# A change to a kernel

A Trainium2 kernel in Tile. Each change is traced through the code before it is run; then its result is given, and at the end why.

## The inputs

From the reference program:

~~~python
D_MODEL = 1024
BATCH = 1
SEQ = 256
DEPTH = 2
HEAD_DIM = 64
ROPE_THETA = 10000.0
RET_HEADS = 4
RET_DK = 64
RET_DV = 64
RET_CHUNK = 128
SWA_Q_HEADS = 6
SWA_KV_HEADS = 2
SWA_WINDOW = 128
SWA_BLOCK = 128
MLA_HEADS = 6
MLA_Q_RANK = 384
MLA_KV_RANK = 256
MLA_NOPE = 64
MLA_ROPE = 32
MLA_V = 64
MLA_BLOCK = 128
RET_W = RET_HEADS * RET_DV
SWA_W = SWA_Q_HEADS * HEAD_DIM
MLA_W = MLA_HEADS * MLA_V
D_MIX = RET_W + SWA_W + MLA_W
IN_SIZES = (
    RET_HEADS * RET_DK,
    RET_HEADS * RET_DK,
    RET_W,
    RET_W,
    SWA_Q_HEADS * HEAD_DIM,
    SWA_KV_HEADS * HEAD_DIM,
    SWA_KV_HEADS * HEAD_DIM,
    MLA_Q_RANK,
    MLA_KV_RANK,
    MLA_ROPE,
)
IN_COLS = sum(IN_SIZES)
N_EXPERTS = 16
N_GROUPS = 4
EXPERTS_PER_GROUP = N_EXPERTS // N_GROUPS
TOP_K = 2
D_EXPERT = 256
DEEPNORM_ALPHA = (2 * DEPTH) ** 0.25
DEEPNORM_BETA = (8 * DEPTH) ** -0.25
LN_EPS = 1e-5
RMS_EPS = 1e-6
NEG_INF = -1e30
kernel_name = "hymba_style_ret_swa_mla_grouped_moe_deepnorm"
def setup_inputs(seed: int = 0) -> dict:
    key = jax.random.key(seed)
    ks = jax.random.split(key, 20)
    f32 = jnp.float32
    nrm = lambda k, shape, s: jax.random.normal(k, shape, f32) * s
    return {
        "x": nrm(ks[0], (BATCH, SEQ, D_MODEL), 1.0),
        "w_in": nrm(ks[1], (DEPTH, D_MODEL, IN_COLS), D_MODEL ** -0.5),
        "ret_gn_w": 1.0 + nrm(ks[2], (DEPTH, RET_W), 0.02),
        "swa_sinks": nrm(ks[3], (DEPTH, SWA_Q_HEADS), 0.5),
        "mla_q_norm_w": 1.0 + nrm(ks[4], (DEPTH, MLA_Q_RANK), 0.02),
        "mla_kv_norm_w": 1.0 + nrm(ks[5], (DEPTH, MLA_KV_RANK), 0.02),
        "mla_w_uq": nrm(ks[6], (DEPTH, MLA_Q_RANK, MLA_HEADS * (MLA_NOPE + MLA_ROPE)), MLA_Q_RANK ** -0.5),
        "mla_w_ukv": nrm(ks[7], (DEPTH, MLA_KV_RANK, MLA_HEADS * (MLA_NOPE + MLA_V)), MLA_KV_RANK ** -0.5),
        "w_out": nrm(ks[8], (DEPTH, D_MIX, D_MODEL), DEEPNORM_BETA * D_MIX ** -0.5),
        "ln1_g": 1.0 + nrm(ks[9], (DEPTH, D_MODEL), 0.02),
        "ln1_b": nrm(ks[10], (DEPTH, D_MODEL), 0.02),
        "router_w": nrm(ks[11], (D_MODEL, N_EXPERTS), D_MODEL ** -0.5),
        "router_bias": nrm(ks[12], (N_EXPERTS,), 0.01),
        "exp_w_gate_up": nrm(ks[13], (DEPTH, N_EXPERTS, D_MODEL, 2 * D_EXPERT), D_MODEL ** -0.5),
        "exp_w_down": nrm(ks[14], (DEPTH, N_EXPERTS, D_EXPERT, D_MODEL), DEEPNORM_BETA * D_EXPERT ** -0.5),
        "ln2_g": 1.0 + nrm(ks[15], (DEPTH, D_MODEL), 0.02),
        "ln2_b": nrm(ks[16], (DEPTH, D_MODEL), 0.02),
    }
def setup_inputs(seed=0):
    import zlib
    import numpy as np
    out = dict(_drawn_inputs(seed))
    spreads = {}
    factors = {'ret_gn_w': 8.0, 'swa_sinks': 8.0, 'mla_q_norm_w': 6.004, 'mla_kv_norm_w': 5.941}
    for name, (base, spread) in spreads.items():
        noise = np.random.default_rng([zlib.crc32(name.encode()), seed]).standard_normal(out[name].shape)
        drawn = base * np.exp(spread * noise) if base else spread * noise
        out[name] = __import__('jax').numpy.asarray(drawn.astype(out[name].dtype))
    for name, factor in factors.items():
        out[name] = (out[name] * factor).astype(out[name].dtype)
    return out
~~~

## The kernel

This version passes the check below.

~~~python
import math
from contextlib import ExitStack
import numpy as np
import concourse.bass as bass
import concourse.tile as tile
from concourse import mybir
from concourse._compat import with_exitstack
F32 = mybir.dt.float32
F32R = mybir.dt.float32r
BF = mybir.dt.bfloat16
I32 = mybir.dt.int32
AF = mybir.ActivationFunctionType
OP = mybir.AluOpType
AX = mybir.AxisListType
DEPTH, D, S, C = 2, 1024, 256, 2336
NE, F = 16, 256
ALPHA = (2 * DEPTH) ** 0.25
LN_EPS, RMS_EPS = 1e-5, 1e-6
NEG = -1e30
CAP = 32
BIG, PICK = 1e30, 2e30
MLA_SCALE = 96.0 ** -0.5
SWA_SCALE = 0.125
K_COSR, K_SINR, K_COSM, K_SINM = 0, 128, 256, 320
K_ID, K_CAUS, K_WIN, K_DEC, K_TRI, K_SLOT, K_RANK = 384, 512, 640, 896, 1920, 2048, 2080
K_N = 2112
def constants():
    f = np.float32
    out = np.zeros((128, K_N), f)
    def trig(d, oc, os):
        inv = f(10000.0) ** (-np.arange(0, d, 2, dtype=f) / f(d))
        for t in range(2):
            ang = (np.arange(128, dtype=f) + f(128 * t))[:, None] * inv.astype(f)[None, :]
            c, s = np.cos(ang).astype(f), np.sin(ang).astype(f)
            out[:, oc + t * d:oc + (t + 1) * d] = np.concatenate([c, c], 1)
            out[:, os + t * d:os + (t + 1) * d] = np.concatenate([-s, s], 1)
    trig(64, K_COSR, K_SINR)
    trig(32, K_COSM, K_SINM)
    i = np.arange(128)
    out[:, K_ID:K_ID + 128] = np.eye(128)
    out[:, K_CAUS:K_CAUS + 128] = np.where(i[None, :] <= i[:, None], 0, NEG)
    out[:, K_WIN:K_WIN + 128] = np.where(i[None, :] > i[:, None], 0, NEG)
    out[:, K_WIN + 128:K_WIN + 256] = out[:, K_CAUS:K_CAUS + 128]
    for h in range(4):
        lg = math.log(1.0 - 2.0 ** (-5.0 - h))
        rel = (i[None, :] - i[:, None]).astype(np.float64)
        o = K_DEC + 256 * h
        out[:, o:o + 128] = np.where(rel >= 0, np.exp(np.maximum(rel, 0) * lg), 0) * 0.125
        out[:, o + 128:o + 256] = np.exp((128 + rel) * lg) * 0.125
    out[:, K_TRI:K_TRI + 128] = (i[:, None] < i[None, :])
    out[:, K_SLOT:K_SLOT + 32] = np.arange(1, 33)
    out[:, K_RANK:K_RANK + 16] = BIG
    return out
class Arena:
    def __init__(self, n):
        self.segs = [[0, n, 0]]
        self.used = {}
        self.clock = 0
    def take(self, n, top=False):
        fit = [s for s in self.segs if s[1] >= n]
        if not fit:
            return None
        if top:
            s = max(fit, key=lambda s: s[0])
        else:
            low = [s for s in fit if s[0] < LOW]
            after = [s for s in low if s[0] >= self.clock]
            s = (after or low or fit)[0]
            self.clock = s[0] + n
        if top:
            off = s[0] + s[1] - n
        else:
            off = s[0]
            s[0] += n
        s[1] -= n
        if s[1] == 0:
            self.segs.remove(s)
        self.used[off] = n
        return off
    def give(self, off):
        n = self.used.pop(off)
        self.segs.append([off, n, 0])
        self.segs.sort()
        out = []
        for s in self.segs:
            if out and out[-1][0] + out[-1][1] == s[0]:
                out[-1][1] += s[1]
            else:
                out.append(s)
        self.segs = out
class Buf:
    def __init__(self, nc, base, arena, n, name, top=False):
        self.off = arena.take(n, top)
        assert self.off is not None, (name, n, arena.segs)
        self.nc, self.base, self.arena, self.n, self.name, self.t = nc, base, arena, n, name, {}
    def whole(self, dt):
        if dt not in self.t:
            w = 2 if dt == BF else 1
            h = self.nc.alloc_sbuf_tensor_at(self.name + {F32: "", F32R: "_r", BF: "_b"}[dt], [128, self.n * w], dt,
                                             offset=self.base + 4 * self.off)
            self.t[dt] = h.ap()
        return self.t[dt]
    @property
    def ap(self):
        return self.whole(F32)
    def v(self, a=0, b=None, *dims, r=False):
        p = self.whole(F32R if r else F32)[:, a:self.n if b is None else b]
        if len(dims) == 2:
            p = p.rearrange("p (a b) -> p a b", b=dims[1])
        elif len(dims) == 3:
            p = p.rearrange("p (a b c) -> p a b c", b=dims[1], c=dims[2])
        return p
    def part(self, a, b, dt):
        if (a, b, dt) not in self.t:
            h = self.nc.alloc_sbuf_tensor_at(f"{self.name}_{a}_{b}_{dt.name}", [128, b - a], dt,
                                             offset=self.base + 4 * (self.off + a))
            self.t[a, b, dt] = h.ap()
        return self.t[a, b, dt]
    def free(self):
        self.arena.give(self.off)
def f_(ap):
    return ap.bitcast(F32)
def dram(ap, off, dims):
    return bass.AP(tensor=ap.tensor, offset=ap.offset + off, ap=[list(d) for d in dims])
ARENA = 53200
UNIT = 4096
LOW = ARENA - 10 * UNIT
@with_exitstack
def hybrid_decoder_kernel(ctx: ExitStack, tc: tile.TileContext, x, w_in, ret_gn_w, swa_sinks,
                          mla_q_norm_w, mla_kv_norm_w, mla_w_uq, mla_w_ukv, w_out, ln1_g, ln1_b,
                          router_w, router_bias, exp_w_gate_up, exp_w_down, ln2_g, ln2_b, const, out,
                          probe=None):
    nc = tc.nc
    psum = ctx.enter_context(tc.tile_pool(name="ps", bufs=1, space=bass.MemoryType.PSUM))
    base = (nc.sbuf_base + 31) // 32 * 32
    nc.alloc_sbuf_tensor("slab", [128, ARENA], F32)
    P = psum.tile([128, 8, 512], F32, name="psum")
    arena = Arena(ARENA)
    nb = [0]
    def alloc(n, name, top=None):
        if top is None:
            top = n >= 4096
        nb[0] += 1
        return Buf(nc, base, arena, n, f"{name}_{nb[0]}", top)
    act, dve, pe, gp = nc.scalar, nc.vector, nc.tensor, nc.gpsimd
    def copy(e, o, i):
        if e is act:
            act.activation(o, i, AF.Copy)
        else:
            e.tensor_copy(o, i)
    hb = [None]
    Xb = alloc(2048, "x")
    X = Xb.v(0, None, 2, 1024)
    KB = alloc(K_N, "const")
    IDB = alloc(128, "ident")
    ident = IDB.ap
    nc.sync.dma_start(ident, const[:, K_ID:K_ID + 128])
    for t in range(2):
        nc.sync.dma_start(X[:, t], dram(x, 128 * t * D, [[D, 128], [1, D]]))
    def kc(o, n):
        return KB.v(o, o + n)
    def w_src(key):
        kind, l, i = key
        if kind == "in":
            c0, n = i
            return 8 * n, [(0, 8 * n, (8, n), dram(w_in, l * D * C + c0, [[C, 128], [128 * C, 8], [1, n]]))]
        if kind == "u":
            return 3264, [(0, 1728, (3, 576), dram(mla_w_uq, l * 384 * 576, [[576, 128], [128 * 576, 3], [1, 576]])),
                          (1728, 3264, (2, 768), dram(mla_w_ukv, l * 256 * 768, [[768, 128], [128 * 768, 2], [1, 768]]))]
        if kind == "out":
            return 4096, [(0, 4096, (4, 1024), dram(w_out, (l * D + 512 * i) * D, [[D, 128], [128 * D, 4], [1, D]]))]
        if kind == "gu":
            u, h = i
            o = (l * NE + 2 * u) * D * 2 * F + 512 * h * 2 * F
            return 4096, [(0, 4096, (2, 4, 512), dram(exp_w_gate_up, o, [[512, 128], [D * 512, 2], [128 * 512, 4], [1, 512]]))]
        o = (l * NE + 2 * i) * F * D
        return 4096, [(0, 4096, (2, 2, 1024), dram(exp_w_down, o, [[D, 128], [F * D, 2], [128 * D, 2], [1, D]]))]
    B3, B4, B2, B0, B1 = (1536, 512), (2048, 288), (1024, 512), (0, 512), (512, 512)
    stream = []
    for l in range(DEPTH):
        stream += [("in", l, B3), ("in", l, B4), ("u", l, 0), ("in", l, B2), ("in", l, B0), ("in", l, B1),
                   ("out", l, 0), ("out", l, 1)]
        for u in range(8):
            stream += [("gu", l, (u, 0)), ("gu", l, (u, 1)), ("dn", l, u)]
    stream.reverse()
    W = {}
    live = [0]
    limit = [2]
    def pump(n=None):
        if n is not None:
            limit[0] = n
        while stream and live[0] < limit[0] * UNIT:
            n, parts = w_src(stream[-1])
            key = stream.pop()
            b = alloc(UNIT, "w", True)
            live[0] += b.n
            for a, z, dims, src in parts:
                o = b.v(a, z, *dims)
                if key == ("in", 0, B3):
                    for k in range(0, 8, 2):
                        nc.sync.dma_start(o[:, k:k + 2], dram(src, 128 * C * k, [src.ap[0], [src.ap[1][0], 2], src.ap[2]]))
                elif len(dims) == 3:
                    for e in range(dims[0]):
                        nc.sync.dma_start(o[:, e], bass.AP(tensor=src.tensor, offset=src.offset + e * src.ap[1][0],
                                                           ap=[src.ap[0], src.ap[2], src.ap[3]]))
                else:
                    nc.sync.dma_start(o, src)
            W[key] = b
    def wfree(key):
        b = W.pop(key)
        live[0] -= b.n
        b.free()
        pump()
    W_need = lambda key: W[key]
    pump(2)
    nc.sync.dma_start(KB.ap, const)
    small = alloc(64, "small")
    rbias = small.v(0, 16)
    mhalf = small.v(16, 32)
    dve.memset(mhalf, -0.5)
    nc.scalar.dma_start(rbias, dram(router_bias, 0, [[0, 128], [1, NE]]))
    rwb = alloc(128, "router")
    rw = rwb.v(0, None, 8, 16)
    nc.scalar.dma_start(rw, dram(router_w, 0, [[NE, 128], [128 * NE, 8], [1, NE]]))
    par = alloc(64, "par")
    rows = alloc(1024, "rows")
    nrow = alloc(128, "nrow")
    gbA = alloc(2048, "gb")
    gnb = alloc(256, "gn")
    gnr = alloc(256, "gnr")
    hstep = [0]
    def hchunk(n):
        i = hstep[0] % 4
        hstep[0] += 1
        return hb[0].v(1024 * i, 1024 * i + n, r=True)
    trb = alloc(64, "tri")
    CM = alloc(256, "caus2")
    acc_i = [0]
    mis_i = [0]
    def acc():
        acc_i[0] += 1
        return (acc_i[0] - 1) % 4
    def mis():
        mis_i[0] += 1
        return 4 + (mis_i[0] - 1) % 4
    def transpose(o, i, n=128):
        pe.transpose(o, i, ident[:n, :n] if n != 128 else ident)
    def load_rows(l):
        for i, src in enumerate((ln1_g, ln1_b, ln2_g, ln2_b)):
            nc.scalar.dma_start(rows.ap[32 * i:32 * i + 1], dram(src, l * D, [[D, 1], [1, D]]))
        nc.scalar.dma_start(gnr.ap[0:1], dram(ret_gn_w, l * 256, [[256, 1], [1, 256]]))
    def norm_rows(i):
        for j in range(2):
            gp.partition_broadcast(gbA.v(1024 * j, 1024 * j + 1024), rows.ap[64 * i + 32 * j:64 * i + 32 * j + 1])
    st = alloc(384, "stats")
    st_i = [0]
    def stat(n):
        if st_i[0] + n > 384:
            st_i[0] = 0
        o = st_i[0]
        st_i[0] += n
        return st.v(o, o + n)
    def rstd(var, eps, n, scale=1.0):
        a, b = stat(n), stat(n)
        dve.tensor_scalar(a, var, scale, eps, op0=OP.mult, op1=OP.add)
        gp.tensor_tensor(b, a, mhalf[:, 0:n], op=OP.pow)
        return b
    lnst = alloc(24, "lnst").v(0, None, 2, 12)
    def ln_stats(t, j):
        dve.bn_stats(lnst[:, t, 6 * j:6 * j + 6], X[:, t, 512 * j:512 * j + 512])
    def layer_norm(t, gb):
        mv = stat(2)
        dve.bn_aggr(mv, lnst[:, t].rearrange("p (a b) -> p a b", b=6))
        rs = rstd(mv[:, 1:2], LN_EPS, 1)
        for j in range(2):
            z = X[:, t, 512 * j:512 * j + 512]
            dve.scalar_tensor_tensor(z, z, mv[:, 0:1], gb.v(512 * j, 512 * j + 512), op0=OP.subtract, op1=OP.mult)
            dve.scalar_tensor_tensor(z, z, rs, gb.v(1024 + 512 * j, 1536 + 512 * j), op0=OP.mult, op1=OP.add)
    def split_T(src_of, t, n_k, H, L, scale=None):
        tt = slice(128 * t, 128 * t + 128)
        for k0 in range(0, n_k, 4):
            m = min(4, n_k - k0)
            b = mis()
            for a in range(m):
                transpose(P[:, b, a * 128:a * 128 + 128], src_of(k0 + a))
            if scale is None:
                pv = P[:, b, :128 * m].rearrange("p (a b) -> p a b", b=128)
                act.activation(H[:, k0:k0 + m, tt], pv, AF.Copy)
                dve.tensor_sub(L[:, k0:k0 + m, tt], pv, f_(H[:, k0:k0 + m, tt]))
            else:
                for a in range(m):
                    pv = P[:, b, 128 * a:128 * a + 128]
                    sc = scale[:, k0 + a:k0 + a + 1]
                    act.activation(H[:, k0 + a, tt], pv, AF.Copy, scale=sc)
                    dve.scalar_tensor_tensor(L[:, k0 + a, tt], pv, sc, f_(H[:, k0 + a, tt]), op0=OP.mult, op1=OP.subtract)
    def split_w(b, o, n, h=None):
        h = hchunk(n) if h is None else h
        w, wl = b.v(o, o + n), b.part(o, o + n, F32R)
        act.activation(h, w, AF.Copy)
        dve.tensor_sub(wl, w, f_(h))
        return h, wl
    def mm3(o, xh, xl, wh, wl, first, last):
        pe.matmul(o, xh, wh, start=first, stop=False)
        pe.matmul(o, xh, wl, start=False, stop=False)
        pe.matmul(o, xl, wh, start=False, stop=last)
    def rope(o, i, cos, sin, nh, d):
        h = d // 2
        t2 = alloc(nh * d, "rope")
        tv = t2.v(0, None, nh, d)
        cb = cos[:, None, :].to_broadcast([128, nh, d])
        for s in range(2):
            dve.tensor_mul(tv[:, :, s * h:s * h + h], i[:, :, h - s * h:d - s * h],
                           sin[:, None, s * h:s * h + h].to_broadcast([128, nh, h]))
        dve.tensor_mul(o, i, cb)
        gp.tensor_tensor(o, o, tv, op=OP.add)
        t2.free()
    def mixers(l):
        hb[0] = alloc(4096, "h")
        XHL = alloc(4096, "xT")
        XH, XL = XHL.v(0, 2048, 8, 256, r=True), XHL.v(2048, 4096, 8, 256, r=True)
        for t in range(2):
            split_T(lambda k: X[:, t, 128 * k:128 * k + 128], t, 8, XH, XL)
        pump(5)
        gq, gkv, sink = par.v(0, 3), par.v(3, 5), par.v(8, 14)
        nc.scalar.dma_start(nrow.ap[0:3], dram(mla_q_norm_w, l * 384, [[128, 3], [1, 128]]))
        nc.scalar.dma_start(nrow.ap[3:5], dram(mla_kv_norm_w, l * 256, [[128, 2], [1, 128]]))
        b = mis()
        transpose(P[:, b, 0:5], nrow.ap[0:5], 5)
        copy(act, par.v(0, 5), P[:, b, 0:5])
        nc.scalar.dma_start(sink, dram(swa_sinks, l * 6, [[0, 128], [1, 6]]))
        sink8 = par.v(16, 22)
        gp.tensor_scalar(sink8, sink, 1.0 / SWA_SCALE, 1.0, op0=OP.mult, op1=OP.mult)
        load_rows(l)
        gp.partition_broadcast(gnb.ap, gnr.ap[0:1])
        norm_rows(0)
        def project(blk, evac):
            n = blk[1]
            b = W[("in", l, blk)]
            banks = [acc(), acc()]
            for k0 in range(0, 8, 2):
                h, lo = split_w(b, k0 * n, 2 * n)
                for k in (k0, k0 + 1):
                    wh, wl = (y[:, (k - k0) * n:(k - k0 + 1) * n] for y in (h, lo))
                    for t in range(2):
                        mm3(P[:, banks[t], :n], XH[:, k, 128 * t:128 * t + 128], XL[:, k, 128 * t:128 * t + 128],
                            wh, wl, k == 0, k == 7)
            for t in range(2):
                evac(t, P[:, banks[t], :n])
            wfree(("in", l, blk))
        def rms(t, p, n, dst):
            junk = alloc(n, "junk")
            ss = stat(1)
            act.activation(junk.ap, p, AF.Square, accum_out=ss)
            rs = rstd(ss, RMS_EPS, 1, 1.0 / n)
            act.activation(dst, p, AF.Copy, scale=rs)
            junk.free()
        SV = alloc(256, "sv")
        sv = SV.v(0, None, 2, 128)
        CQ = alloc(768, "cq")
        cq = CQ.v(0, None, 2, 384)
        CKV = alloc(512, "ckv")
        ckv = CKV.v(0, None, 2, 256)
        KPE = alloc(64, "kpe")
        kpe = KPE.v(0, None, 2, 32)
        def ev3(t, p):
            copy(dve, sv[:, t], p[:, 0:128])
            rms(t, p[:, 128:512], 384, cq[:, t])
        def ev4(t, p):
            rms(t, p[:, 0:256], 256, ckv[:, t])
            rope(kpe[:, t:t + 1], p[:, 256:288][:, None, :], kc(K_COSM + 32 * t, 32), kc(K_SINM + 32 * t, 32), 1, 32)
        project(B3, ev3)
        project(B4, ev4)
        CT = alloc(2560, "cT")
        cqH, cqL = CT.v(0, 768, 3, 256, r=True), CT.v(768, 1536, 3, 256, r=True)
        ckH, ckL = CT.v(1536, 2048, 2, 256, r=True), CT.v(2048, 2560, 2, 256, r=True)
        for t in range(2):
            split_T(lambda k: cq[:, t, 128 * k:128 * k + 128], t, 3, cqH, cqL, gq)
            split_T(lambda k: ckv[:, t, 128 * k:128 * k + 128], t, 2, ckH, ckL, gkv)
        CQ.free()
        CKV.free()
        SQK = alloc(1024, "sqk")
        sqk = SQK.v(0, None, 2, 512)
        project(B2, lambda t, p: copy(act if t else dve, sqk[:, t], p))
        wu = W[("u", l, 0)]
        Q = alloc(1152, "mq")
        q = Q.ap.rearrange("p (t h d) -> p t h d", t=2, h=6)
        K = alloc(1152, "mk")
        k_ = K.ap.rearrange("p (t h d) -> p t h d", t=2, h=6)
        V = alloc(768, "mv")
        v = V.ap.rearrange("p (t h d) -> p t h d", t=2, h=6)
        uqs = [split_w(wu, 576 * i, 576) for i in range(3)]
        for t in range(2):
            for hf in range(2):
                b = mis()
                for i in range(3):
                    mm3(P[:, b, :288], cqH[:, i, 128 * t:128 * t + 128], cqL[:, i, 128 * t:128 * t + 128],
                        uqs[i][0][:, 288 * hf:288 * hf + 288], uqs[i][1][:, 288 * hf:288 * hf + 288], i == 0, i == 2)
                pv = P[:, b, :288].rearrange("p (h d) -> p h d", d=96)
                act.activation(q[:, t, 3 * hf:3 * hf + 3, 0:64], pv[:, :, 0:64], AF.Copy)
                rope(q[:, t, 3 * hf:3 * hf + 3, 64:96], pv[:, :, 64:96], kc(K_COSM + 32 * t, 32),
                     kc(K_SINM + 32 * t, 32), 3, 32)
        uks = [split_w(wu, 1728 + 768 * i, 768) for i in range(2)]
        for t in range(2):
            for hf in range(2):
                b = mis()
                for i in range(2):
                    mm3(P[:, b, :384], ckH[:, i, 128 * t:128 * t + 128], ckL[:, i, 128 * t:128 * t + 128],
                        uks[i][0][:, 384 * hf:384 * hf + 384], uks[i][1][:, 384 * hf:384 * hf + 384], i == 0, i == 1)
                pv = P[:, b, :384].rearrange("p (h d) -> p h d", d=128)
                act.activation(k_[:, t, 3 * hf:3 * hf + 3, 0:64], pv[:, :, 0:64], AF.Copy)
                dve.tensor_copy(v[:, t, 3 * hf:3 * hf + 3, :], pv[:, :, 64:128])
            gp.tensor_copy(k_[:, t, :, 64:96], kpe[:, t][:, None, :].to_broadcast([128, 6, 32]))
        CT.free()
        wfree(("u", l, 0))
        KPE.free()
        QT = alloc(1536, "qT")
        qT = QT.v(0, None, 6, 256)
        KT = alloc(1536, "kT")
        kT = KT.v(0, None, 6, 256)
        for h0 in range(0, 6, 2):
            for src, dst, e in ((q, qT, act), (k_, kT, dve)):
                b = mis()
                for a in range(2):
                    for t in range(2):
                        transpose(P[:96, b, (2 * a + t) * 128:(2 * a + t + 1) * 128], src[:, t, h0 + a])
                copy(e, dst[:96, h0:h0 + 2], P[:96, b].rearrange("p (a b) -> p a b", b=256))
        Q.free()
        K.free()
        MIX = alloc(4096, "mixT")
        mH, mL = MIX.v(0, 2048, 8, 256, r=True), MIX.v(2048, 4096, 8, 256, r=True)
        def attend(kcix, s0, s1, banks, mask1, scale, vof, snk=None):
            sb = [alloc(384, "p0"), alloc(384, "p1")]
            pts = [alloc(384, "pt0"), alloc(384, "pt1")]
            mx, nb, sm, rc, es = (stat(4) for _ in range(5))
            part = ((0, 128), (128, 384))
            for u in range(2):
                init = -3.0e38 if snk is None else sink8[:, snk + u:snk + u + 1]
                for t, (a, z) in enumerate(part):
                    c = 2 * u + t
                    dve.tensor_tensor_reduce(out=sb[u].v(a, z), in0=(s0, s1)[t][u],
                                             in1=mask1 if t else kc(K_CAUS, 128), scale=1.0, scalar=init,
                                             op0=OP.add, op1=OP.max, accum_out=mx[:, c:c + 1])
                dve.tensor_scalar(nb[:, 2 * u:2 * u + 2], mx[:, 2 * u:2 * u + 2], -scale, None, op0=OP.mult)
                for t, (a, z) in enumerate(part):
                    c = 2 * u + t
                    act.activation(sb[u].v(a, z), sb[u].v(a, z), AF.Exp, bias=nb[:, c:c + 1], scale=scale,
                                   accum_out=sm[:, c:c + 1])
            if snk is not None:
                dve.tensor_tensor(es.rearrange("p (u t) -> p u t", t=2), nb.rearrange("p (u t) -> p u t", t=2),
                                  sink[:, snk:snk + 2][:, :, None].to_broadcast([128, 2, 2]), op=OP.add)
                act.activation(es, es, AF.Exp)
                dve.tensor_add(sm, sm, es)
            dve.reciprocal(rc, sm)
            for u in range(2):
                for t, (a, z) in enumerate(part):
                    dve.tensor_scalar(sb[u].v(a, z), sb[u].v(a, z), rc[:, 2 * u + t:2 * u + t + 1], None, op0=OP.mult)
                for i in range(3):
                    transpose(P[:, banks[u], 128 * i:128 * i + 128], sb[u].v(128 * i, 128 * i + 128))
                copy(act if u else dve, pts[u].ap, P[:, banks[u], :384])
            b = banks[0]
            for u in range(2):
                pe.matmul(P[64 * u:64 * u + 64, b, 0:256], vof(u, 0), pts[u].v(0, 256), start=True, stop=False,
                          skip_group_check=True)
            for u in range(2):
                pe.matmul(P[64 * u:64 * u + 64, b, 128:256], vof(u, 1), pts[u].v(256, 384), start=False, stop=True,
                          skip_group_check=True)
            act.activation(mH[:, kcix], P[:, b, 0:256], AF.Copy)
            dve.tensor_sub(mL[:, kcix], P[:, b, 0:256], f_(mH[:, kcix]))
            for x_ in sb + pts:
                x_.free()
        def latent(pr):
            banks = [mis(), mis()]
            for u in range(2):
                h, b = 2 * pr + u, banks[u]
                pe.matmul(P[:, b, 0:128], qT[:96, h, 0:128], kT[:96, h, 0:128], start=True, stop=True)
                pe.matmul(P[:, b, 128:384], qT[:96, h, 128:256], kT[:96, h, :], start=True, stop=True)
            attend(5 + pr, [P[:, b, 0:128] for b in banks], [P[:, b, 128:384] for b in banks], banks, CM.ap, MLA_SCALE,
                   lambda u, t: v[:, t, 2 * pr + u, :])
        def window(pr):
            banks = [mis(), mis()]
            kvs = [(2 * pr + u) // 3 for u in range(2)]
            for t in range(2):
                n = 128 * (t + 1)
                kk = kvv[:, 2 * kvs[0]:2 * kvs[0] + 2, 0:n] if kvs[0] == kvs[1] else kvv[:, 0:4:3, 0:n]
                pe.matmul(P[:, banks[t], 0:2 * n], sqT[:, pr, 128 * t:128 * t + 128], kk, start=True, stop=True)
            attend(2 + pr, [P[:, banks[0], 128 * u:128 * u + 128] for u in range(2)],
                   [P[:, banks[1], 256 * u:256 * u + 256] for u in range(2)], banks, kc(K_WIN, 256), SWA_SCALE,
                   lambda u, t: sv[:, t, 64 * kvs[u]:64 * kvs[u] + 64], 2 * pr)
        for pr in range(3):
            latent(pr)
        V.free()
        QT.free()
        KT.free()
        pump(6)
        RQK = alloc(1024, "rqk")
        rqk = RQK.v(0, None, 2, 512)
        def ev0(t, p):
            rope(rqk[:, t].rearrange("p (h d) -> p h d", d=64), p.rearrange("p (h d) -> p h d", d=64),
                 kc(K_COSR + 64 * t, 64), kc(K_SINR + 64 * t, 64), 8, 64)
        project(B0, ev0)
        SQT = alloc(768, "sqT")
        sqT = SQT.v(0, None, 3, 256)
        b = mis()
        for a in range(2):
            for t in range(2):
                transpose(P[:, b, (2 * a + t) * 128:(2 * a + t + 1) * 128], sqk[:, t, 128 * a:128 * a + 128])
        copy(act, sqT[:, 0:2], P[:, b].rearrange("p (a b) -> p a b", b=256))
        b = mis()
        for a in range(2):
            for t in range(2):
                transpose(P[:, b, (2 * a + t) * 128:(2 * a + t + 1) * 128], sqk[:, t, 256 + 128 * a:384 + 128 * a])
        copy(dve, sqT[:, 2], P[:, b, 0:256])
        kvar = alloc(1024, "kvar")
        gp.memset(kvar.ap, 0.0)
        kvv = kvar.v(0, None, 4, 256)
        for kv in range(2):
            for u in range(2):
                copy(act if u else dve, kvv[64 * u:64 * u + 64, 2 * kv + u], P[64 * kv:64 * kv + 64, b, 256:512])
        SQK.free()
        for pr in range(3):
            window(pr)
        kvar.free()
        SV.free()
        SQT.free()
        RV = alloc(512, "rv")
        rv = RV.v(0, None, 2, 256)
        RG = alloc(512, "rg")
        rg = RG.v(0, None, 2, 256)
        def ev1(t, p):
            copy(act, rv[:, t], p[:, 0:256])
            th = alloc(256, "tanh")
            act.activation(th.ap, p[:, 256:512], AF.Tanh, scale=0.5)
            dve.scalar_tensor_tensor(th.ap, th.ap, 1.0, p[:, 256:512], op0=OP.add, op1=OP.mult)
            dve.scalar_tensor_tensor(rg[:, t], th.ap, 0.5, gnb.ap, op0=OP.mult, op1=OP.mult)
            th.free()
        project(B1, ev1)
        XHL.free()
        RKT = alloc(512, "rkT")
        rkT = RKT.v(0, None, 2, 256)
        qvar = alloc(1024, "qvar")
        gp.memset(qvar.ap, 0.0)
        qvv = qvar.v(0, None, 2, 512)
        for pr in range(2):
            b = mis()
            for a, c0 in ((0, 128 * pr), (1, 256 + 128 * pr)):
                for t in range(2):
                    transpose(P[:, b, (2 * a + t) * 128:(2 * a + t + 1) * 128], rqk[:, t, c0:c0 + 128])
            copy(act, rkT[:, pr], P[:, b, 256:512])
            for u in range(2):
                copy(dve if u else act, qvv[64 * u:64 * u + 64, pr, 256 * u:256 * u + 256], P[64 * u:64 * u + 64, b, 0:256])
        RQK.free()
        RO = alloc(512, "ro")
        ro = RO.v(0, None, 2, 256)
        ATs = []
        for pr in range(2):
            AT = alloc(768, "AT")
            ATs.append(AT)
            b0, b1 = mis(), mis()
            pe.matmul(P[:, b0, :], rkT[:, pr, 0:128], qvv[:, pr], start=True, stop=True)
            pe.matmul(P[:, b1, 0:256], rkT[:, pr, 128:256],
                      qvv[:, pr].rearrange("p (u i) -> p u i", u=2)[:, :, 128:256], start=True, stop=True)
            dve.tensor_mul(AT.v(0, 512), P[:, b0, :], kc(K_DEC + 512 * pr, 512))
            dve.tensor_mul(AT.v(512, 768, 2, 128), P[:, b1, 0:256].rearrange("p (u i) -> p u i", u=2),
                           kc(K_DEC + 512 * pr, 512).rearrange("p (u i) -> p u i", u=2)[:, :, 0:128])
        for t in range(2):
            b = mis()
            for h in range(4):
                at0, at1 = ATs[h // 2].v(0, 512), ATs[h // 2].v(512, 768, 2, 128)
                u = h % 2
                o = P[:, b, 64 * h:64 * h + 64]
                pe.matmul(o, at0[:, 256 * u + 128 * t:256 * u + 128 * t + 128], rv[:, 0, 64 * h:64 * h + 64],
                          start=True, stop=t == 0)
                if t:
                    pe.matmul(o, at1[:, u], rv[:, 1, 64 * h:64 * h + 64], start=False, stop=True)
            mv = stat(8).rearrange("p (u a) -> p u a", a=2)
            for h in range(4):
                bs = stat(6)
                dve.bn_stats(bs, P[:, b, 64 * h:64 * h + 64])
                dve.bn_aggr(mv[:, h], bs)
            rs = rstd(mv[:, :, 1], LN_EPS, 4)
            o3, g3 = (y.rearrange("p (h d) -> p h d", d=64) for y in (ro[:, t], rg[:, t]))
            dve.tensor_tensor(o3, P[:, b, 0:256].rearrange("p (h d) -> p h d", d=64),
                              mv[:, :, 0:1].to_broadcast([128, 4, 64]), op=OP.subtract)
            gp.tensor_tensor(g3, g3, rs[:, :, None].to_broadcast([128, 4, 64]), op=OP.mult)
            dve.tensor_mul(ro[:, t], ro[:, t], rg[:, t])
            b = mis()
            for pr in range(2):
                transpose(P[:, b, 128 * pr:128 * pr + 128], ro[:, t, 128 * pr:128 * pr + 128])
            pv = P[:, b, 0:256].rearrange("p (a b) -> p a b", b=128)
            act.activation(mH[:, 0:2, 128 * t:128 * t + 128], pv, AF.Copy)
            dve.tensor_sub(mL[:, 0:2, 128 * t:128 * t + 128], pv, f_(mH[:, 0:2, 128 * t:128 * t + 128]))
        for x_ in ATs + [RV, RG, RKT, RO, qvar]:
            x_.free()
        R = Routing(l)
        order = (5, 6, 7, 2, 3, 4, 0, 1)
        for j in range(2):
            hs = {}
            for k in order:
                h = hb[0].v(512 * k, 512 * k + 512, r=True)
                hs[k] = split_w(W[("out", l, k // 4)], 1024 * (k % 4) + 512 * j, 512, h)
            for t in range(2):
                bk = 2 * t + j
                for k in order:
                    mm3(P[:, bk, :], mH[:, k, 128 * t:128 * t + 128], mL[:, k, 128 * t:128 * t + 128],
                        hs[k][0], hs[k][1], k == order[0], k == order[-1])
                z = X[:, t, 512 * j:512 * j + 512]
                dve.scalar_tensor_tensor(z, z, ALPHA, P[:, bk, :], op0=OP.mult, op1=OP.add)
                ln_stats(t, j)
                if j:
                    layer_norm(t, gbA)
                    R.route(t)
        pump(0)
        hb[0].free()
        wfree(("out", l, 0))
        wfree(("out", l, 1))
        MIX.free()
        return R
    def mask_init():
        gp.memset(CM.v(0, 128), 0.0)
        gp.tensor_copy(CM.v(128, 256), kc(K_CAUS, 128))
    mask_init()
    class Routing:
        def __init__(self, l):
            self.l = l
            arena.clock = 0
            self.SX = alloc(80, "route2")
            self.GT = alloc(1024, "gt")
            self.gt = self.GT.v(0, None, 2, 512, r=True)
            self.X1T = alloc(2048, "x1T")
            self.x1T = self.X1T.v(0, None, 8, 256)
            self.OHb = alloc(1024, "oh")
            self.oh = self.OHb.v(0, None, 2, 512, r=True)
            self.OHG = alloc(1024, "ohg")
            self.ohg = self.OHG.v(0, None, 2, 512)
            self.SM = alloc(640, "route")
            self.gex = self.SX.v(0, 32, 2, 16)
            self.qs = self.SX.v(32, 64)
            self.gs = self.SX.v(64, 72, 2, 4)
            self.gsp = self.SX.v(72, 80)
        def route(self, t):
            x1T, oh, ohg, gt = self.x1T, self.oh, self.ohg, self.gt
            tt = slice(128 * t, 128 * t + 128)
            m = self.SM.v(320 * t, 320 * t + 320)
            for g in range(2):
                b = mis()
                for a in range(4):
                    transpose(P[:, b, 128 * a:128 * a + 128], X[:, t, 128 * (4 * g + a):128 * (4 * g + a) + 128])
                copy(act if g else dve, x1T[:, 4 * g:4 * g + 4, tt], P[:, b].rearrange("p (a b) -> p a b", b=128))
            b = mis()
            for k in range(8):
                pe.matmul(P[:16, b, 0:128], rw[:, k], x1T[:, k, tt], start=k == 0, stop=k == 7)
            lt = m[:16, 0:128]
            copy(act, lt, P[:16, b, 0:128])
            b = mis()
            transpose(P[:, b, 0:16], lt, 16)
            sc, bi = m[:, 128:144], m[:, 144:160]
            act.activation(sc, P[:, b, 0:16], AF.Sigmoid)
            dve.tensor_add(bi, sc, rbias)
            b4 = bi.rearrange("p (g a) -> p g a", a=4)
            rev = bass.AP(tensor=b4.tensor, offset=b4.offset + 3, ap=[list(b4.ap[0]), [4, 4], [-1, 2]])
            pr6 = m[:, 160:184].rearrange("p (g a) -> p g a", a=6)
            dve.tensor_add(pr6[:, :, 0:2], b4[:, :, 0:2], b4[:, :, 2:4])
            dve.tensor_add(pr6[:, :, 2:4], b4[:, :, 0:4:2], b4[:, :, 1:4:2])
            dve.tensor_add(pr6[:, :, 4:6], b4[:, :, 0:2], rev)
            gv, mb = m[:, 184:196], m[:, 196:220]
            gp.tensor_copy(gv[:, 4:12], kc(K_RANK, 8))
            gp.tensor_copy(mb[:, 16:24], kc(K_RANK, 8))
            dve.tensor_reduce(gv[:, 0:4], pr6, axis=AX.X, op=OP.max)
            t8 = m[:, 220:228]
            dve.max(t8, gv[:, 0:11])
            dve.match_replace(gv[:, 0:11], t8, gv[:, 0:11], PICK)
            dve.tensor_scalar(gv[:, 0:4], gv[:, 0:4], PICK, -BIG, op0=OP.is_lt, op1=OP.mult)
            dve.tensor_tensor(mb[:, 0:16].rearrange("p (g a) -> p g a", a=4), b4,
                              gv[:, 0:4][:, :, None].to_broadcast([128, 4, 4]), op=OP.add)
            u8 = m[:, 228:236]
            dve.max(u8, mb[:, 0:22])
            dve.match_replace(mb[:, 0:22], u8, mb[:, 0:22], PICK)
            mk = self.SM.whole(BF)[:, 2 * (320 * t + 240):2 * (320 * t + 240) + 16]
            dve.tensor_scalar(mk, mb[:, 0:16], PICK, None, op0=OP.is_equal)
            b = mis()
            pe.matmul(P[:, b, 0:16], trib, mk, start=True, stop=True)
            q = self.qs[:, 16 * t:16 * t + 16]
            dve.scalar_tensor_tensor(q, P[:, b, 0:16], 1.0, mk, op0=OP.add, op1=OP.mult)
            dve.tensor_tensor(oh[:, t].rearrange("p (e s) -> p e s", s=CAP),
                              q[:, :, None].to_broadcast([128, 16, CAP]),
                              kc(K_SLOT, CAP)[:, None, :].to_broadcast([128, 16, CAP]), op=OP.is_equal)
            ssum = stat(1)
            gate = m[:, 256:272]
            dve.scalar_tensor_tensor(gate, sc, 1.0, mk, op0=OP.mult, op1=OP.mult, accum_out=ssum)
            dve.reciprocal(ssum, ssum)
            dve.tensor_scalar(gate, gate, ssum, None, op0=OP.mult)
            dve.scalar_tensor_tensor(self.gex[:, t], q, float(CAP), gate, op0=OP.is_gt, op1=OP.mult)
            gp.tensor_tensor(ohg[:, t].rearrange("p (e s) -> p e s", s=CAP),
                             f_(oh[:, t]).rearrange("p (e s) -> p e s", s=CAP),
                             gate[:, :, None].to_broadcast([128, 16, CAP]), op=OP.mult)
        def gather(self, t):
            act.activation(self.x1[0][:, t], X[:, t], AF.Copy)
            dve.tensor_sub(self.x1[1][:, t], X[:, t], f_(self.x1[0][:, t]))
            gp.tensor_scalar(X[:, t], X[:, t], ALPHA, 1.0, op0=OP.mult, op1=OP.mult)
            for k in range(8):
                b = every()
                for i in range(2):
                    pe.matmul(P[:, b, :], self.x1[i][:, t, 128 * k:128 * k + 128], self.oh[:, t], start=i == 0, stop=i == 1)
                copy(act if k % 2 else dve, self.xg[k // 4][:, k % 4, :, t, :], P[:, b].rearrange("p (e s) -> p e s", s=CAP))
    ev_i = [0]
    def every():
        ev_i[0] += 1
        return (ev_i[0] - 1) % 8
    def experts(R):
        l = R.l
        norm_rows(1)
        R.XHL = alloc(4096, "x1HL")
        R.x1 = [R.XHL.v(0, 2048, 2, 1024, r=True), R.XHL.v(2048, 4096, 2, 1024, r=True)]
        XG = [alloc(4096, "xg0"), alloc(4096, "xg1")]
        R.xg = [y.ap.rearrange("p (k e t s) -> p k e t s", k=4, e=16, t=2) for y in XG]
        xg, gt, ohg = R.xg, R.gt, R.ohg
        pump(6)
        qm, qmx = stat(1), stat(1)
        dve.tensor_reduce(qm, R.qs, axis=AX.X, op=OP.max)
        b = every()
        transpose(P[0:1, b, 0:128], qm)
        dve.tensor_reduce(qmx[0:1], P[0:1, b, 0:128], axis=AX.X, op=OP.max)
        qi = stat(1).bitcast(I32)
        dve.tensor_copy(qi[0:1], qmx[0:1])
        for t in range(2):
            R.gather(t)
        for t in range(2):
            b = every()
            for g in range(4):
                transpose(P[:, b, 128 * g:128 * g + 128], ohg[:, t, 128 * g:128 * g + 128])
            dve.tensor_reduce(R.gs[:, t], P[:, b].rearrange("p (g i) -> p g i", i=128), axis=AX.X, op=OP.add)
            dve.tensor_scalar(gt[:, t], P[:, b], 0.0, None, op0=OP.is_gt)
        for par_ in range(2):
            for ei in range(2):
                for t in range(2):
                    qd, so = 64 * ei + 32 * t, 32 * (2 * par_ + ei)
                    act.activation(R.gsp[qd:qd + 32, par_:8:2], R.gs[so:so + 32, t], AF.Copy, scale=0.5)
        R.XHL.free()
        R.SM.free()
        R.OHb.free()
        R.OHG.free()
        ovf = nc.values_load(qi[0:1, 0:1])
        with tc.If(ovf > CAP):
            overflow(l, R.x1T, R.gex)
        R.X1T.free()
        pump(7)
        for u in range(8):
            g, pb = u // 2, u % 2
            bk = 4 + u % 2
            for hf in range(2):
                w = W[("gu", l, (u, hf))].v(0, None, 2, 4, 512)
                for k in range(4):
                    for e in range(2):
                        pe.matmul(P[64 * e:64 * e + 64, bk, :], xg[hf][:, k, 2 * u + e].rearrange("p t s -> p (t s)"),
                                  w[:, e, k], start=hf == 0 and k == 0, stop=hf == 1 and k == 3, skip_group_check=True)
                wfree(("gu", l, (u, hf)))
            TH = alloc(256, "th")
            dst = alloc(256, "a")
            act.activation(TH.ap, P[:, bk, 0:256], AF.Tanh, scale=0.5)
            dve.scalar_tensor_tensor(TH.ap, TH.ap, 1.0, P[:, bk, 0:256], op0=OP.add, op1=OP.mult)
            dve.scalar_tensor_tensor(dst.ap, TH.ap, R.gsp[:, u:u + 1], P[:, bk, 256:512], op0=OP.mult, op1=OP.mult)
            TH.free()
            for f in range(2):
                transpose(P[:, bk, 128 * f:128 * f + 128], dst.v(128 * f, 128 * f + 128))
            dst.free()
            AT = alloc(256, "aT")
            copy(act, AT.ap, P[:, bk, 0:256])
            w = W[("dn", l, u)].v(0, None, 2, 2, 1024)
            if pb == 0:
                YE = alloc(4096, "ye")
                yH, yL = YE.v(0, 2048, 2, 1024, r=True), YE.v(2048, 4096, 2, 1024, r=True)
            for j in range(2):
                for f in range(2):
                    for e in range(2):
                        pe.matmul(P[64 * e:64 * e + 64, 6 + j, :], AT.v(128 * f + 64 * e, 128 * f + 64 * e + 64),
                                  w[:, e, f, 512 * j:512 * j + 512], start=f == 0, stop=f == 1, skip_group_check=True)
                for t in range(2):
                    for ei in range(2):
                        so, qd = 64 * ei + 32 * t, 32 * (2 * pb + ei)
                        pv = P[so:so + 32, 6 + j, :]
                        jj = slice(512 * j, 512 * j + 512)
                        act.activation(yH[qd:qd + 32, t, jj], pv, AF.Copy)
                        dve.tensor_sub(yL[qd:qd + 32, t, jj], pv, f_(yH[qd:qd + 32, t, jj]))
            wfree(("dn", l, u))
            AT.free()
            if pb == 1:
                for t in range(2):
                    for j in range(2):
                        for i, y in enumerate((yH, yL)):
                            pe.matmul(P[:, 2 * t + j, :], gt[:, t, 128 * g:128 * g + 128],
                                      y[:, t, 512 * j:512 * j + 512], start=g == 0 and i == 0,
                                      stop=g == 3 and i == 1, skip_group_check=True)
                YE.free()
        for t in range(2):
            for j in range(2):
                z = X[:, t, 512 * j:512 * j + 512]
                dve.tensor_add(z, z, P[:, 2 * t + j, :])
                ln_stats(t, j)
            layer_norm(t, gbA)
        for bf in (R.GT, R.SX, *XG):
            bf.free()
        acc_i[0] = 0
    def overflow(l, x1T, gex):
        wt = [alloc(512, "ow0"), alloc(512, "ow1")]
        wd = alloc(1024, "owd")
        th, a_, at = alloc(256, "oth"), alloc(256, "oa"), alloc(256, "oat")
        for e in range(NE):
            for t in range(2):
                for k in range(8):
                    w = wt[k % 2].ap
                    nc.sync.dma_start(w, dram(exp_w_gate_up, ((l * NE + e) * D + 128 * k) * 512, [[512, 128], [1, 512]]))
                    pe.matmul(P[:, 4, :], x1T[:, k, 128 * t:128 * t + 128], w, start=k == 0, stop=k == 7)
                act.activation(th.ap, P[:, 4, 0:256], AF.Tanh, scale=0.5)
                dve.scalar_tensor_tensor(th.ap, th.ap, 1.0, P[:, 4, 0:256], op0=OP.add, op1=OP.mult)
                dve.scalar_tensor_tensor(a_.ap, th.ap, 0.5, P[:, 4, 256:512], op0=OP.mult, op1=OP.mult)
                dve.tensor_scalar(a_.ap, a_.ap, gex[:, t, e:e + 1], None, op0=OP.mult)
                for f in range(2):
                    transpose(P[:, 5, 128 * f:128 * f + 128], a_.v(128 * f, 128 * f + 128))
                copy(act, at.ap, P[:, 5, 0:256])
                for f in range(2):
                    nc.sync.dma_start(wd.ap, dram(exp_w_down, ((l * NE + e) * F + 128 * f) * D, [[D, 128], [1, D]]))
                    for j in range(2):
                        pe.matmul(P[:, 6 + j, :], at.v(128 * f, 128 * f + 128), wd.v(512 * j, 512 * j + 512),
                                  start=f == 0, stop=f == 1)
                for j in range(2):
                    z = X[:, t, 512 * j:512 * j + 512]
                    dve.tensor_add(z, z, P[:, 6 + j, :])
        for b in wt + [wd, th, a_, at]:
            b.free()
    trib = trb.whole(BF)
    dve.tensor_copy(trib, kc(K_TRI, 128))
    for l in range(DEPTH):
        R = mixers(l)
        if probe is not None and probe(tc, nc, l, "mix", X, out):
            return
        experts(R)
        if probe is not None and probe(tc, nc, l, "moe", X, out):
            return
    for t in range(2):
        nc.sync.dma_start(dram(out, 128 * t * D, [[D, 128], [1, D]]), X[:, t])
_INS = ["x", "w_in", "ret_gn_w", "swa_sinks", "mla_q_norm_w", "mla_kv_norm_w", "mla_w_uq", "mla_w_ukv", "w_out",
        "ln1_g", "ln1_b", "router_w", "router_bias", "exp_w_gate_up", "exp_w_down", "ln2_g", "ln2_b"]
def kernel(**inputs):
    import concourse.bacc as _bacc
    from concourse.bass_utils import run_bass_kernel_spmd as _run
    nc = _bacc.Bacc("TRN2", target_bir_lowering=False, num_devices=1)
    arrays, args = {}, []
    for name in _INS:
        a = np.ascontiguousarray(inputs[name])
        arrays[f"in_{name}_dram"] = a
        args.append(nc.dram_tensor(f"in_{name}_dram", a.shape, mybir.dt.from_np(a.dtype), kind="ExternalInput").ap())
    arrays["in_const_dram"] = constants()
    args.append(nc.dram_tensor("in_const_dram", (128, K_N), F32, kind="ExternalInput").ap())
    o = nc.dram_tensor("out_0_dram", (1, S, D), F32, kind="ExternalOutput").ap()
    with tile.TileContext(nc) as tc:
        hybrid_decoder_kernel(tc, *args, o)
    r = _run(nc, [arrays], core_ids=[0])
    return r.results[0]["out_0_dram"]
~~~

## The check

Each version is built for the chip and then run in the instruction-level simulator with its race detector on. The run must end, and the outputs must be finite and agree with the reference within bounds. A version can fail by a data race, a semaphore race, a deadlock, NaN or inf, wrong values, a read of memory that it has not written, or a refusal by the build. The simulator fills memory that was never written with NaN and refuses most reads of bytes that still belong to an earlier tile. Tile gives a tile its slot at its first write; tiles of one tag take their slots in the order in which the code first writes them, while other ready work may be reordered; a deadlock over slots is found when the kernel is built.

## Change 1, to the kernel above

~~~diff
--- before.py
+++ after.py
@@ -163,19 +163,26 @@
         kind, l, i = key
         if kind == "in":
             c0, n = i
-            return 8 * n, [(0, 8 * n, (8, n), dram(w_in, l * D * C + c0, [[C, 128], [128 * C, 8], [1, n]]))]
+            return [(2 * n * c, 2 * n * c + 2 * n, (2, n),
+                     dram(w_in, (l * D + 256 * c) * C + c0, [[C, 128], [128 * C, 2], [1, n]])) for c in range(4)]
         if kind == "u":
-            return 3264, [(0, 1728, (3, 576), dram(mla_w_uq, l * 384 * 576, [[576, 128], [128 * 576, 3], [1, 576]])),
-                          (1728, 3264, (2, 768), dram(mla_w_ukv, l * 256 * 768, [[768, 128], [128 * 768, 2], [1, 768]]))]
+            return ([(576 * c, 576 * c + 576, (1, 576), dram(mla_w_uq, (l * 384 + 128 * c) * 576, [[576, 128], [0, 1], [1, 576]]))
+                     for c in range(3)] +
+                    [(1728 + 768 * c, 2496 + 768 * c, (1, 768),
+                      dram(mla_w_ukv, (l * 256 + 128 * c) * 768, [[768, 128], [0, 1], [1, 768]])) for c in range(2)])
         if kind == "out":
-            return 4096, [(0, 4096, (4, 1024), dram(w_out, (l * D + 512 * i) * D, [[D, 128], [128 * D, 4], [1, D]]))]
+            return [(1024 * c, 1024 * c + 1024, (2, 512),
+                     dram(w_out, (l * D + 256 * c) * D + 512 * i, [[D, 128], [128 * D, 2], [1, 512]])) for c in OUT_ORDER]
         if kind == "gu":
             u, h = i
             o = (l * NE + 2 * u) * D * 2 * F + 512 * h * 2 * F
-            return 4096, [(0, 4096, (2, 4, 512), dram(exp_w_gate_up, o, [[512, 128], [D * 512, 2], [128 * 512, 4], [1, 512]]))]
+            return [(2048 * e, 2048 * e + 2048, (4, 512), dram(exp_w_gate_up, o + e * D * 512, [[512, 128], [128 * 512, 4], [1, 512]]))
+                    for e in range(2)]
         o = (l * NE + 2 * i) * F * D
-        return 4096, [(0, 4096, (2, 2, 1024), dram(exp_w_down, o, [[D, 128], [F * D, 2], [128 * D, 2], [1, D]]))]
+        return [(2048 * e, 2048 * e + 2048, (2, 1024), dram(exp_w_down, o + e * F * D, [[D, 128], [128 * D, 2], [1, D]]))
+                for e in range(2)]
     B3, B4, B2, B0, B1 = (1536, 512), (2048, 288), (1024, 512), (0, 512), (512, 512)
+    OUT_ORDER = (3, 2, 1, 0)
     stream = []
     for l in range(DEPTH):
         stream += [("in", l, B3), ("in", l, B4), ("u", l, 0), ("in", l, B2), ("in", l, B0), ("in", l, B1),
@@ -190,21 +197,12 @@
         if n is not None:
             limit[0] = n
         while stream and live[0] < limit[0] * UNIT:
-            n, parts = w_src(stream[-1])
             key = stream.pop()
             b = alloc(UNIT, "w", True)
             live[0] += b.n
-            for a, z, dims, src in parts:
-                o = b.v(a, z, *dims)
-                if key == ("in", 0, B3):
-                    for k in range(0, 8, 2):
-                        nc.sync.dma_start(o[:, k:k + 2], dram(src, 128 * C * k, [src.ap[0], [src.ap[1][0], 2], src.ap[2]]))
-                elif len(dims) == 3:
-                    for e in range(dims[0]):
-                        nc.sync.dma_start(o[:, e], bass.AP(tensor=src.tensor, offset=src.offset + e * src.ap[1][0],
-                                                           ap=[src.ap[0], src.ap[2], src.ap[3]]))
-                else:
-                    nc.sync.dma_start(o, src)
+            for a, z, dims, src in w_src(key):
+                o = b.part(a, z, F32).rearrange("p (a b) -> p a b", b=dims[1])
+                nc.sync.dma_start(o, src)
             W[key] = b
     def wfree(key):
         b = W.pop(key)
@@ -295,7 +293,7 @@
                     dve.scalar_tensor_tensor(L[:, k0 + a, tt], pv, sc, f_(H[:, k0 + a, tt]), op0=OP.mult, op1=OP.subtract)
     def split_w(b, o, n, h=None):
         h = hchunk(n) if h is None else h
-        w, wl = b.v(o, o + n), b.part(o, o + n, F32R)
+        w, wl = b.part(o, o + n, F32), b.part(o, o + n, F32R)
         act.activation(h, w, AF.Copy)
         dve.tensor_sub(wl, w, f_(h))
         return h, wl
@@ -592,12 +590,14 @@
         for x_ in ATs + [RV, RG, RKT, RO, qvar]:
             x_.free()
         R = Routing(l)
-        order = (5, 6, 7, 2, 3, 4, 0, 1)
+        order = (6, 7, 5, 4, 2, 3, 0, 1)
         for j in range(2):
             hs = {}
-            for k in order:
-                h = hb[0].v(512 * k, 512 * k + 512, r=True)
-                hs[k] = split_w(W[("out", l, k // 4)], 1024 * (k % 4) + 512 * j, 512, h)
+            wo = W[("out", l, j)]
+            for c in OUT_ORDER:
+                h, lo = split_w(wo, 1024 * c, 1024)
+                for i in range(2):
+                    hs[2 * c + i] = h[:, 512 * i:512 * i + 512], lo[:, 512 * i:512 * i + 512]
             for t in range(2):
                 bk = 2 * t + j
                 for k in order:
@@ -609,9 +609,10 @@
                 if j:
                     layer_norm(t, gbA)
                     R.route(t)
+            if j == 0:
+                wfree(("out", l, 0))
         pump(0)
         hb[0].free()
-        wfree(("out", l, 0))
         wfree(("out", l, 1))
         MIX.free()
         return R
@@ -748,11 +749,12 @@
             g, pb = u // 2, u % 2
             bk = 4 + u % 2
             for hf in range(2):
-                w = W[("gu", l, (u, hf))].v(0, None, 2, 4, 512)
+                wb = W[("gu", l, (u, hf))]
+                w = [wb.part(2048 * e, 2048 * e + 2048, F32).rearrange("p (k c) -> p k c", c=512) for e in range(2)]
                 for k in range(4):
                     for e in range(2):
                         pe.matmul(P[64 * e:64 * e + 64, bk, :], xg[hf][:, k, 2 * u + e].rearrange("p t s -> p (t s)"),
-                                  w[:, e, k], start=hf == 0 and k == 0, stop=hf == 1 and k == 3, skip_group_check=True)
+                                  w[e][:, k], start=hf == 0 and k == 0, stop=hf == 1 and k == 3, skip_group_check=True)
                 wfree(("gu", l, (u, hf)))
             TH = alloc(256, "th")
             dst = alloc(256, "a")
@@ -765,7 +767,8 @@
             dst.free()
             AT = alloc(256, "aT")
             copy(act, AT.ap, P[:, bk, 0:256])
-            w = W[("dn", l, u)].v(0, None, 2, 2, 1024)
+            wb = W[("dn", l, u)]
+            w = [wb.part(2048 * e, 2048 * e + 2048, F32).rearrange("p (k c) -> p k c", c=1024) for e in range(2)]
             if pb == 0:
                 YE = alloc(4096, "ye")
                 yH, yL = YE.v(0, 2048, 2, 1024, r=True), YE.v(2048, 4096, 2, 1024, r=True)
@@ -773,7 +776,7 @@
                 for f in range(2):
                     for e in range(2):
                         pe.matmul(P[64 * e:64 * e + 64, 6 + j, :], AT.v(128 * f + 64 * e, 128 * f + 64 * e + 64),
-                                  w[:, e, f, 512 * j:512 * j + 512], start=f == 0, stop=f == 1, skip_group_check=True)
+                                  w[e][:, f, 512 * j:512 * j + 512], start=f == 0, stop=f == 1, skip_group_check=True)
                 for t in range(2):
                     for ei in range(2):
                         so, qd = 64 * ei + 32 * t, 32 * (2 * pb + ei)
~~~

### Trace

1. The hunks, in order.
- `w_src`: returns only the parts, cut into chunks. "in" has 4 chunks of `2*n` words, "u" has 3 of 576 and 2 of 768. "out" buffer `i` is now column half `i`, in 4 chunks of 1024. "gu" and "dn" have 2 chunks of 2048.
- `OUT_ORDER = (3, 2, 1, 0)` is new.
- `pump`: every DMA writes `b.part(a, z, F32)` in place of a view of `b.whole`. The B3 and 3-dim special cases go.
- `split_w`: reads `w` through `b.part(o, o + n, F32)`.
- Output projection: new `order`, splits of 1024 through `hchunk`, `hs` rebuilt. Banks `2*t + j` are unchanged.
- `wfree(("out", l, 0))` moves inside the loop, after `j == 0`.
- `experts`: "gu" and "dn" weights are read through `wb.part(2048*e, 2048*e + 2048, F32)`.

2. "in" addresses. Does chunk `c` hold the rows that `project` expects? The source offset is `(l*D + 256*c)*C + c0` with dims `[[C,128],[128*C,2],[1,n]]`, so slot `a` holds rows `256c + 128a + p`, that is `k = 2c + a`. `project` calls `split_w(b, k0*n, 2*n)` for `k0` = 0, 2, 4, 6. For `n = 512` the ranges are 0..1024, 1024..2048, 2048..3072, 3072..4096. For `n = 288` they are 0..576 up to 1728..2304. These equal `(2*n*c, 2*n*c + 2*n)`, so the cache key `(a, b, dt)` in `part` returns the tensor that the DMA wrote. The last row is `256*3 + 128 + 127 = 1023`, inside layer `l`.

3. "u" addresses. The uq chunks are 0..576, 576..1152, 1152..1728, matching `split_w(wu, 576*i, 576)`. The ukv chunks are 1728..2496 and 2496..3264, matching `split_w(wu, 1728 + 768*i, 768)`. Row offsets `128*c` end at 383 and 255. The middle dim `[0, 1]` has step 0 and count 1 on the source side. The Trainium skill, page "DMA: Bandwidth & Descriptors", allows a source to repeat and warns of destinations that name an element twice. Here the destination `[128, 1, 576]` names each element once, and the last dim is contiguous.

4. "gu" and "dn". For "gu", `o + e*D*512` moves one expert (1024 × 512 elements), dims `[128*512, 4]` give `k`, and `w[e][:, k]` is `[128, 512]`, the same data as the old `w[:, e, k]`. For "dn", `e*F*D` moves one expert, `[128*D, 2]` gives `f`, and `w[e]` is `[128, 2, 1024]`, sliced by `512*j`. Last trip `u = 7, e = 1` reaches expert 15. Writer and reader use key `(2048e, 2048e + 2048, F32)`; operands stay fp32 in SBUF, legal for TensorE.

5. "out" addresses. Chunk `c` of buffer `i` has offset `(l*D + 256*c)*D + 512*i`, rows `256c + 128a + p`, columns `512i..512i+512`. Word range `1024c + 512a` therefore holds row block `k = 2c + a`. The line `hs[2*c + i] = h[:, 512*i:512*i + 512], ...` assigns exactly that block. `wo = W[("out", l, j)]` supplies column half `j`, which is added into `X[:, t, 512*j:512*j + 512]`. `order` is a permutation of 0..7, with `start` on `k = 6` and `stop` on `k = 1`; each group owns bank 0, 2 (`j = 0`) or 1, 3 (`j = 1`). The product is the same sum in another order.

6. Do the four high halves overwrite each other? `hchunk` takes slot `hstep % 4` of 1024 words in the 4096-word `hb[0]`. Four consecutive calls give four distinct slots whatever the phase. Layer 0 makes 5×4 + 3 + 2 = 25 calls before this loop, so `c` = 3, 2, 1, 0 use slots 1, 2, 3, 0 for both `j`. Layer 1 begins at 33, adds 25, reaches 58, and uses slots 2, 3, 0, 1. The `j = 1` splits are traced after all `j = 0` matmuls, on the same tensor `hb[0].whole(F32R)`, so Tile's write-after-read tracking holds them back.

7. Aliasing by name. The DMA writes the F32 part; `act.activation(h, w, AF.Copy)` reads it; `dve.tensor_sub(wl, w, f_(h))` reads it and writes the F32R part over the same bytes. The first two edges lie on one tensor name. The overwrite follows the ScalarE read because it also reads `h`, which that activation produces. Matmuls read `wl` under the name the subtraction wrote. Each chunk is split once, so no F32 read follows the overwrite. Names include `dt.name` and the range, so they are distinct. Offsets `4*(off + a)` use multiples of 576, 768 or 1024 words, all multiples of 32 bytes.

8. Reuse of freed arena space. A new buffer at an old offset gets new tensor names, and its first DMA must follow the old readers. The lines that track overlap between tensors from `alloc_sbuf_tensor_at` are not printed. What the printed lines show: every byte a reader touches is first written under the reader's own name, and every `wfree` stands after its readers in trace order.

9. The moved `wfree(("out", l, 0))`. Its readers are the four splits and the `j = 0` matmuls, all traced before it. Nothing later looks up that key. It calls `pump()` with limit 6, set by `pump(6)`. Counting: after `pump(6)` B0, B1, out0, out1, gu(0,0), gu(0,1) are live. Freeing B0 loads dn0; freeing B1 loads gu(1,0). Both out buffers are resident before the loop. Freeing out0 drops the count to 5 and loads gu(1,1).

10. Does that extra allocation fit? `b.free()` returns 4096 words just before `alloc(UNIT, "w", True)`, so a fitting segment exists. After `pump(0)`, `hb[0]`, out1 and `MIX` are freed: five weight units remain, against four before. `experts` then takes `x1HL`, two `xg`, and `pump(6)` brings weights to six in both versions: nine units. The three freed blocks and the unit that `XHL.free()` released earlier cover the four new units. Later `R.XHL.free()`, `pump(7)` and `ye` give 7 + 2 + 1 = 10 units, equal to `ARENA - LOW = 10*UNIT`. All top allocations are whole units, so placement shifts but the count does not. The low region gets the same sequence of requests; `overflow` buffers are small and go low.

11. Deadlock? The gu(1,1) DMA likely waits on `j = 0` matmuls, whose weights were issued earlier on the sync queue. The `R.route` work of `j = 1` needs no later DMA. No cycle forms. The removed branches in `pump` carried no waits of their own.

12. Weighing. Steps 2 to 5 match addresses, step 6 clears slot reuse, step 10 clears space. The riskiest new access is the gu(1,1) DMA into space freed mid-loop; `if j == 0: wfree(("out", l, 0))` stands after the last matmul reading it, which closes it in trace order. The residual risks are the unprinted overlap tracking and arena placement. The forecast is a pass.

Verdict before the run: it passes the check (chance of passing: 84 in 100).

### Result

The version passed the check.

## Why change 1 passed

A near version read memory that it had not written, or went out of bounds:

~~~text
RuntimeError: Attempt to read data for sbuf tensor w_4_0_1024_float32_141 (id: 32) accessed memory that's potentially conflicting with
  - w_4_64 (line 99, id: 9)
~~~

From that version to this one (the hunks that bear on the fault; 5 others are left out):

~~~diff
--- before.py
+++ after.py
@@ -164,17 +164,24 @@
         if kind == "in":
             c0, n = i
-            return 8 * n, [(0, 8 * n, (8, n), dram(w_in, l * D * C + c0, [[C, 128], [128 * C, 8], [1, n]]))]
+            return [(2 * n * c, 2 * n * c + 2 * n, (2, n),
+                     dram(w_in, (l * D + 256 * c) * C + c0, [[C, 128], [128 * C, 2], [1, n]])) for c in range(4)]
         if kind == "u":
-            return 3264, [(0, 1728, (3, 576), dram(mla_w_uq, l * 384 * 576, [[576, 128], [128 * 576, 3], [1, 576]])),
-                          (1728, 3264, (2, 768), dram(mla_w_ukv, l * 256 * 768, [[768, 128], [128 * 768, 2], [1, 768]]))]
+            return ([(576 * c, 576 * c + 576, (1, 576), dram(mla_w_uq, (l * 384 + 128 * c) * 576, [[576, 128], [0, 1], [1, 576]]))
+                     for c in range(3)] +
+                    [(1728 + 768 * c, 2496 + 768 * c, (1, 768),
+                      dram(mla_w_ukv, (l * 256 + 128 * c) * 768, [[768, 128], [0, 1], [1, 768]])) for c in range(2)])
         if kind == "out":
-            return 4096, [(0, 4096, (4, 1024), dram(w_out, (l * D + 512 * i) * D, [[D, 128], [128 * D, 4], [1, D]]))]
+            return [(1024 * c, 1024 * c + 1024, (2, 512),
+                     dram(w_out, (l * D + 256 * c) * D + 512 * i, [[D, 128], [128 * D, 2], [1, 512]])) for c in OUT_ORDER]
         if kind == "gu":
             u, h = i
             o = (l * NE + 2 * u) * D * 2 * F + 512 * h * 2 * F
-            return 4096, [(0, 4096, (2, 4, 512), dram(exp_w_gate_up, o, [[512, 128], [D * 512, 2], [128 * 512, 4], [1, 512]]))]
+            return [(2048 * e, 2048 * e + 2048, (4, 512), dram(exp_w_gate_up, o + e * D * 512, [[512, 128], [128 * 512, 4], [1, 512]]))
+                    for e in range(2)]
         o = (l * NE + 2 * i) * F * D
-        return 4096, [(0, 4096, (2, 2, 1024), dram(exp_w_down, o, [[D, 128], [F * D, 2], [128 * D, 2], [1, D]]))]
+        return [(2048 * e, 2048 * e + 2048, (2, 1024), dram(exp_w_down, o + e * F * D, [[D, 128], [128 * D, 2], [1, D]]))
+                for e in range(2)]
     B3, B4, B2, B0, B1 = (1536, 512), (2048, 288), (1024, 512), (0, 512), (512, 512)
+    OUT_ORDER = (3, 2, 1, 0)
     stream = []
     for l in range(DEPTH):
@@ -191,19 +198,10 @@
             limit[0] = n
         while stream and live[0] < limit[0] * UNIT:
-            n, parts = w_src(stream[-1])
             key = stream.pop()
             b = alloc(UNIT, "w", True)
             live[0] += b.n
-            for a, z, dims, src in parts:
-                o = b.v(a, z, *dims)
-                if key == ("in", 0, B3):
-                    for k in range(0, 8, 2):
-                        nc.sync.dma_start(o[:, k:k + 2], dram(src, 128 * C * k, [src.ap[0], [src.ap[1][0], 2], src.ap[2]]))
-                elif len(dims) == 3:
-                    for e in range(dims[0]):
-                        nc.sync.dma_start(o[:, e], bass.AP(tensor=src.tensor, offset=src.offset + e * src.ap[1][0],
-                                                           ap=[src.ap[0], src.ap[2], src.ap[3]]))
-                else:
-                    nc.sync.dma_start(o, src)
+            for a, z, dims, src in w_src(key):
+                o = b.part(a, z, F32).rearrange("p (a b) -> p a b", b=dims[1])
+                nc.sync.dma_start(o, src)
             W[key] = b
     def wfree(key):
~~~

The weakest place is the match between the tensor name a weight DMA writes and the name `split_w` reads. The deciding rule comes from the check and the message, not from a skill page: most reads through one tensor are refused while the bytes belong to another.

In the near version `split_w` already read `b.part(o, o + n, F32)`, while `pump` still wrote `b.v(a, z, *dims)`, a view of `b.whole`. The fourth `alloc`, after `x`, `const` and `ident`, is the B3 weight buffer. Its whole tensor is `w_4`, and its first split, `split_w(b, 0, 1024)`, reads `w_4_0_1024_float32`. That is the pair in the message. The starting kernel was safe because DMA and split both went through `b.v`.

This version writes `o = b.part(a, z, F32)`, and `part` caches on `(a, b, dt)`. The new `w_src` cuts each weight at the readers' ranges: `2 * n` words for "in" (1024, or 576 for B4), three of 576 and two of 768 from 1728 for "u", 1024 for "out", 2048 for "gu" and "dn". Each reader therefore gets the tensor that the DMA wrote. The F32R part is written by `dve.tensor_sub(wl, w, f_(h))` before any matmul reads it.

What the name mismatch would do on a chip is not run.

The trace in hindsight. The forecast was right. Step 2 decided it by matching the `part` cache keys of DMA and split, and steps 3 and 4 carried the match on.

Step 7, "multiples of 576, 768 or 1024 words", is false: 2496 is a multiple of none, though 9984 bytes is 312 × 32.

Step 10, "`overflow` buffers are small and go low", is false: `LOW` is 12240, permanent buffers take 8984, `route2`, `gt` and `x1T` hold 3152, leaving 104 words for 2816.

Step 8 rested on unprinted overlap tracking. Step 11 guessed where gu(1,1) lands; `take` picks the highest segment that fits. The pass settles the space doubt, and the reuse doubts for the simulator on the paths that ran. Step 12 ranked the name match too low.

To carry over. When a change moves a DMA or a reader between aliased tensors made by `alloc_sbuf_tensor_at` over the same bytes, list the writer's and every reader's range and dtype and check that each read goes through the tensor that last wrote those bytes.
